# A change to a kernel

A Trainium2 kernel in raw Bass. Each change is traced through the code before it is run; then its result is given, and at the end why.

## The inputs

From the reference program:

~~~python
D_MODEL = 1024
BATCH = 1
SEQ = 256
DEPTH = 2
N_MIXERS = 2
N_GLA_LAYERS = (DEPTH + 1) // 2
N_SB_LAYERS = DEPTH // 2
D_FF = 2816
EPS = 1e-6
GLA_HEADS = 4
GLA_DK = D_MODEL // 2
GLA_DV = D_MODEL
GLA_HK = GLA_DK // GLA_HEADS
GLA_HV = GLA_DV // GLA_HEADS
GLA_GATE_RANK = 16
GLA_GATE_TAU = 16.0
GLA_CHUNK = 64
GLA_IN_COLS = GLA_DK + GLA_DK + GLA_DV + GLA_DV + GLA_GATE_RANK
SB_HEADS = 16
SB_HD = D_MODEL // SB_HEADS
SB_QBLOCK = 128
SB_IN_COLS = 3 * D_MODEL
DEPTH_2 = 1
D_MIX = D_MODEL
D_CONV = D_MIX // 2
D_ATTN = D_MIX - D_CONV
CONV_WIDTH = 3
CONV_GROUPS = 8
HEAD_DIM = 64
V_DIM = 2 * HEAD_DIM
N_HEADS = D_ATTN // V_DIM
Q_WIDTH = N_HEADS * 2 * HEAD_DIM
D_IN = 3 * D_CONV + 2 * Q_WIDTH + N_HEADS * V_DIM
Q_BLOCK = 128
N_EXPERT_GROUPS = 4
EXPERTS_PER_GROUP = 8
TOP_K = 2
D_EXPERT = D_MODEL // 2
_drawn_inputs = setup_inputs
def setup_inputs(seed=0):
    out = dict(first_inputs(seed))
    for name, value in second_inputs(seed + 1).items():
        if name != "x":
            out[name + "_2"] = value
    return out
def setup_inputs(seed=0):
    import zlib
    import numpy as np
    out = dict(_drawn_inputs(seed))
    spreads = {}
    factors = {'conv_out_g_2': 12.511,
     'q_norm_g_2': 4.094,
     'k_norm_g_2': 4.936,
     'lambda_k2_2': 3.907,
     'attn_subln_g_2': 13.408,
     'lambda_q1_2': 2.948,
     'ffn_norm_g_2': 5.352}
    for name, (base, spread) in spreads.items():
        noise = np.random.default_rng([zlib.crc32(name.encode()), seed]).standard_normal(out[name].shape)
        drawn = base * np.exp(spread * noise) if base else spread * noise
        out[name] = __import__('jax').numpy.asarray(drawn.astype(out[name].dtype))
    for name, factor in factors.items():
        out[name] = (out[name] * factor).astype(out[name].dtype)
    return out
~~~

## The kernel

This version passes the check below. Parts that the changes do not touch are left out, as marked.

~~~python
from contextlib import ExitStack
import numpy as np
import concourse.bass as bass
from concourse import mybir
F32 = mybir.dt.float32
F32R = mybir.dt.float32r
I32 = mybir.dt.int32
U32 = mybir.dt.uint32
ALU = mybir.AluOpType
ACT = mybir.ActivationFunctionType
AX = mybir.AxisListType.X
P = 128
TOKENS = 256
TT = TOKENS // P
D = 1024
KD = D // P
EPS = 1e-6
BANK = 512
SLOT = 2048
RING = 3
D_FF = 2816
CHUNK = 256
N_CHUNKS = D_FF // CHUNK
FFN_PIECES = 3 * N_CHUNKS
IN_CHUNKS = 6
IN_PIECES = 2 * IN_CHUNKS
OUT_PIECES = 4
HALF_D = 512
GLA_HEADS, GLA_K, GLA_V, GLA_RANK = 4, 128, 256, 16
GLA_TAU = 16.0
GLA_COLS = IN_CHUNKS * BANK + GLA_RANK
LEVELS = [64, 32, 16, 8, 4, 2, 1]
SB_HEADS, SB_HD = 16, 64
GROUP = 4
SB_GROUPS = SB_HEADS // GROUP
DA_HEADS, DA_HD, DA_V = 4, 64, 128
# ... lines 37 to 40 left out
GROUPS, PER_GROUP, EXPERTS = 4, 8, 32
# ... lines 42 to 47 left out
FIRST_PIECE = {}
_at = 0
for _name, _n in [("ffn0", FFN_PIECES), ("gla_in", IN_PIECES), ("gla_out", OUT_PIECES), ("ffn1", FFN_PIECES),
                  ("ffn2", FFN_PIECES), ("sb_in", IN_PIECES), ("sb_out", OUT_PIECES), ("ffn3", FFN_PIECES),
# ... lines 52 to 58 stand in the diff
        def sb(name, shape, dt=F32):
            return ctx.enter_context(nc.sbuf_tensor(name, shape, dt))
        def sem(name):
            return ctx.enter_context(nc.semaphore(name))
        raw = sb("raw", [P, RING, SLOT])
        high = sb("high", [P, RING, SLOT], F32R)
        low = sb("low", [P, RING, SLOT], F32R)
        hT_high = sb("hT_high", [P, KD, TOKENS], F32R)
        hT_low = sb("hT_low", [P, KD, TOKENS], F32R)
# ... lines 68 to 74 left out
        gain = sb("gain", [P, 2, D])
        square = sb("square", [P, D])
        proj = sb("proj", [P, TT, GLA_COLS])
        stat = sb("stat", [P, 64])
        eps = sb("eps", [P, 1])
        ident = sb("ident", [P, P])
# ... lines 81 to 89 left out
        gkw_high = sb("gkw_high", [P, KD, GLA_RANK], F32R)
        gkw_low = sb("gkw_low", [P, KD, GLA_RANK], F32R)
# ... lines 92 to 103 left out
        psum = ctx.enter_context(nc.psum_tensor("psum", [P, 8, BANK], F32))
        def banks(a, n=1):
            return psum[:, a:a + n, :].rearrange("p b n -> p (b n)")
        Y = [banks(0, 2), banks(2, 2)]
        GU = [banks(4), banks(5)]
        TURN_A = banks(6)
        TURN_X = banks(7)
        conv_rows = nc.dram_tensor("conv_rows", (TOKENS + CONV_W - 1, D_CONV), F32, kind="Internal").ap()
        landed = [sem(f"landed{i}") for i in range(2 * RING)]
# ... lines 113 to 122 stand in the diff
        a_turned, a_high, a_low = sem("a_turned"), sem("a_high"), sem("a_low")
        in_first, in_copied = sem("in_first"), [sem("in_copied0"), sem("in_copied1")]
        g = {n: sem("gla_" + n) for n in ("rank", "rank_sb", "rankT", "rankT_sb", "z", "abs", "ln", "qkT", "q_sb",
                                          "k_sb", "diff", "decay", "scaled", "scores", "kept", "out", "sq", "silu", "summed", "roots")}
        s = {n: sem("sb_" + n) for n in ("qkT", "q_sb", "k_sb", "z", "z_sb", "ln", "sp", "sums", "arg", "exp", "w",
                                         "out", "out_sb", "even")}
        m = {n: sem("mix_" + n) for n in ("u", "zeros", "stored", "shifted", "qk", "qkT", "q_sb", "k_sb", "dots",
# ... lines 130 to 137 left out
        w_in = {"gla_in": t["gla_w_in"][0], "sb_in": t["sb_w_in"][0], "mix_in": t["w_in_2"][0]}
        w_out = {"gla_out": t["gla_w_out"][0], "sb_out": t["sb_w_out"][0], "mix_out": t["w_out_2"][0]}
        ffns = [(t[f"ffn{1 + i % 2}_w_gate"][i // 2], t[f"ffn{1 + i % 2}_w_up"][i // 2],
                 t[f"ffn{1 + i % 2}_w_down"][i // 2]) for i in range(4)]
        gains = [t["ffn1_norm"][0], t["mix_norm"][0], t["ffn2_norm"][0], t["ffn1_norm"][1], t["mix_norm"][1],
                 t["ffn2_norm"][1], t["final_norm"], t["attn_norm_g_2"][0], t["ffn_norm_g_2"][0]]
        TURN_OF_NORM = {0: 0, 1: 1, 2: 3, 3: 4, 4: 5, 5: 7, 7: 8, 8: 10}
        GLA_TURN, SB_TURN, MIX_TURN = 2, 6, 9
        H_ORDER = ["n0", "n1", "gla", "n2", "n3", "n4", "sb", "n5", "n7", "mix", "n8"]
# ... lines 147 to 159 left out
        def piece_loads(sp, p, r, parts):
            slots = RING if p < MOE + RING else 2 * RING
            if p >= RING or not isinstance(r, int):
                sp.wait_ge(split, p - slots + 1 + scales_with(r, 3))
            if p == MOE + RING:
                sp.wait_ge(h_ready, 2 * H_ORDER.index("mix") + TT)
            for dst, src in parts:
                sp.dma_start(dst, src).then_inc(landed_of(p, r)[0], 16)
# ... lines 168 to 176 left out
        def product(pe, psum_out, lhs_high, lhs_low, rhs_high, rhs_low, start, stop=False):
            pe.matmul(psum_out, lhs_high, rhs_high, start=start, stop=False, skip_group_check=True)
            pe.matmul(psum_out, lhs_high, rhs_low, start=False, stop=False, skip_group_check=True)
            return pe.matmul(psum_out, lhs_low, rhs_high, start=False, stop=stop, skip_group_check=True)
        def gate_up_parts(p, w_gate, w_up, half, col):
            dst = raw_of(p).rearrange("p (k n) -> p k n", k=4)
            rows = slice(half * 4 * P, (half + 1) * 4 * P)
            return [(dst[:, :, i * CHUNK:(i + 1) * CHUNK],
                     w[rows, bass.ds(col, CHUNK)].rearrange("(k p) n -> p k n", p=P)) for i, w in enumerate((w_gate, w_up))]
# ... lines 186 to 189 left out
        def in_parts(p, w, half, n):
            dst = raw_of(p).rearrange("p (k n) -> p k n", k=4)
            src = w[half * 4 * P:(half + 1) * 4 * P, n * BANK:(n + 1) * BANK].rearrange("(k p) n -> p k n", p=P)
            return [(dst[:, 2 * i:2 * i + 2, :], src[:, 2 * i:2 * i + 2, :]) for i in range(2)]
        def four_k(buf, p):
            return buf[:, p % RING, :].rearrange("p (k n) -> p k n", k=4)
        def two_k(buf, p):
            return buf[:, p % RING, :].rearrange("p (k n) -> p k n", k=2)
        def ffn_loads(sp, i):
# ... lines 199 to 206 left out
            last = b + FFN_PIECES - 1
            piece_loads(sp, last, 0, down_parts(last, w_down, (N_CHUNKS - 1) * CHUNK))
        def in_loads(sp, name):
            for n in range(IN_CHUNKS):
                for half in range(2):
                    p = FIRST_PIECE[name] + 2 * n + half
                    piece_loads(sp, p, 0, in_parts(p, w_in[name], half, n))
        def out_loads(sp, name):
# ... lines 215 to 277 stand in the diff
                q = p + half
                pe.wait_ge(split, q + 1 + scales_with(r, 3))
                for tt in range(TT):
                    for k in range(4):
                        kk = 4 * half + k
                        tok = slice(tt * P, (tt + 1) * P)
                        ins = product(pe, GU[tt], hT_high[:, kk, tok], hT_low[:, kk, tok], four_k(high, q)[:, k, :],
                                      four_k(low, q)[:, k, :], start=kk == 0, stop=kk == KD - 1)
# ... lines 286 to 291 stand in the diff
                for k in range(2):
# ... lines 293 to 319 stand in the diff
                act.activation(gate[:, tt, :], GU[tt][:, 0:CHUNK], ACT.Silu).then_inc(gate_ready, 1)
        def gate_dve(dve, count):
            for tt in range(TT):
                dve.wait_ge(gate_ready, count + tt + 1 - 2)
                dve.tensor_tensor(act_tok[:, tt, :], gate[:, tt, :], GU[tt][:, CHUNK:2 * CHUNK],
                                  ALU.mult).then_inc(act_ready, 1)
        def flat(buf):
            return buf[:, :, :].rearrange("p k n -> p (k n)")
        def ffn_act(act, i):
            b, done = FIRST_PIECE[f"ffn{i}"], N_CHUNKS * i
# ... lines 330 to 339 left out
        def ffn_dve(dve, i):
            b, done = FIRST_PIECE[f"ffn{i}"], N_CHUNKS * i
            def chunk(p, r, number):
# ... lines 343 to 346 left out
                dve.tensor_tensor(flat(aT_low), TURN_A, flat(aT_high).bitcast(F32), ALU.subtract).then_inc(a_low, 1)
                split_piece(dve, p + 2, r)
            chunk(b + 2, 0, done + 1)
# ... lines 350 to 375 stand in the diff
                round_piece(act, b + 2 * n + 3)
# ... lines 377 to 406 stand in the diff
        def out_dve(dve, name):
# ... lines 408 to 419 left out
        grank = area.take(TT * GLA_RANK)
# ... lines 421 to 423 left out
        STEPS = [P] + LEVELS
# ... lines 425 to 439 stand in the diff
                ins = pe.transpose(TURN_X[0:GLA_RANK, tt * P:(tt + 1) * P], grank[:, tt * GLA_RANK:(tt + 1) * GLA_RANK],
                                   ident[:, :])
            ins.then_inc(g["rankT"], 1)
            for w, off in ((2, 0), (4, 512)):
                for hd in range(GLA_HEADS):
                    for tt in range(TT):
                        dst = banks(w, 2)[:, hd * TOKENS + tt * P:hd * TOKENS + (tt + 1) * P]
# ... lines 447 to 477 left out
            for hd in range(GLA_HEADS):
# ... lines 479 to 482 left out
                cols = slice(hd * GLA_V, (hd + 1) * GLA_V)
                pe.matmul(Y[0][:, cols], diag(0), v(0), start=hd % 2 == 0, stop=True, skip_group_check=True)
                pe.matmul(Y[1][:, cols], diag(1), v(1), start=hd % 2 == 0, stop=False, skip_group_check=True)
# ... lines 486 to 495 stand in the diff
                c = slice(hd * TOKENS, (hd + 1) * TOKENS)
                ins = act.activation(gabs[:, c], banks(0, 2)[:, c], ACT.Abs, bias=bgk[:, hd:hd + 1])
# ... lines 498 to 500 left out
            act.activation(glog, gabs, ACT.Ln, bias=ones[:, 0:1]).then_inc(g["ln"], 1)
            act.activation(gq, banks(2, 2), ACT.Copy, scale=float(GLA_K) ** -0.5).then_inc(g["q_sb"], 1)
            for n, B in enumerate(STEPS):
# ... lines 504 to 509 left out
                act.activation(gek.rearrange("p (m n) -> p m n", **w), v[:, :, 0:B], ACT.Exp,
                               scale=-1.0 / GLA_TAU).then_inc(g["decay"], 1)
            act.wait_ge(g["out"], 1)
            for tt in range(TT):
                act.activation((square[:, :], gdiff)[tt], Y[tt], ACT.Square).then_inc(g["sq"], 1)
            for tt in range(TT):
                act.activation(gsilu[tt], proj[:, tt, 2048:3072], ACT.Silu).then_inc(g["silu"], 1)
# ... lines 517 to 523 stand in the diff
            split_piece(dve, FIRST_PIECE["gla_out"] + 2)
            dve.wait_ge(g["rankT"], 1)
            dve.tensor_copy(grankT[0:GLA_RANK, :], TURN_X[0:GLA_RANK, 0:TOKENS]).then_inc(g["rankT_sb"], 1)
# ... lines 527 to 568 left out
            for tt in range(TT):
                for hd in range(GLA_HEADS):
                    c, n = slice(hd * GLA_V, (hd + 1) * GLA_V), 24 + 4 * tt + hd
                    ins = dve.scalar_tensor_tensor(h[:, tt, c], Y[tt][:, c], stat[:, n:n + 1], gla_gain[:, :],
                                                   ALU.mult, ALU.mult)
# ... lines 574 to 580 stand in the diff
            src = banks(2 + 2 * (n % 2), 2)
# ... lines 582 to 602 left out
        def turn_columns(pe, dst, off, tiles, signal):
            for k in range(tiles):
                for tt in range(TT):
                    ins = pe.transpose(dst[:, k * TOKENS + tt * P:k * TOKENS + (tt + 1) * P],
# ... lines 607 to 613 stand in the diff
            pe.wait_ge(s["q_sb"], 1)
# ... lines 615 to 636 left out
            for gr in range(SB_GROUPS):
# ... lines 638 to 654 left out
                w, dst = sz[gr % 2], banks(6 + gr % 2)
                for i in range(GROUP):
# ... lines 657 to 660 left out
                    to = dst[:, TOKENS + i * SB_HD:TOKENS + (i + 1) * SB_HD]
                    pe.matmul(to, w[:, c * TOKENS + P:(c + 1) * TOKENS], v0, start=False, stop=False,
                              skip_group_check=True)
# ... lines 664 to 671 stand in the diff
            act.wait_ge(s["qkT"], 1)
            act.activation(sq_T, banks(0, 4), ACT.Copy, scale=float(SB_HD) ** -0.5).then_inc(s["q_sb"], 1)
            def softplus_tail(gr):
# ... lines 675 to 680 left out
                act.activation(v, v, ACT.Ln, bias=ones[:, 0:1]).then_inc(s["ln"], 1)
            softplus_tail(0)
            for gr in range(SB_GROUPS):
                if gr + 1 < SB_GROUPS:
# ... lines 685 to 691 stand in the diff
            split_piece(dve, FIRST_PIECE["sb_out"] + 2)
# ... lines 693 to 706 left out
                dve.tensor_tensor(late_part(v), late_part(v), mask, ALU.mult).then_inc(s["sp"], 1)
            copy_z(0)
            softplus(0)
            for gr in range(SB_GROUPS):
# ... lines 711 to 723 left out
                for tt in range(TT):
                    last = gr == SB_GROUPS - 1
                    ins = dve.tensor_copy(h[:, tt, gr * TOKENS:(gr + 1) * TOKENS], src[:, tt * TOKENS:(tt + 1) * TOKENS])
                    if last:
# ... lines 728 to 734 stand in the diff
        mdot = [area.take(2 * 3 * P) for _ in range(2)]
# ... lines 736 to 747 left out
            return proj[:, :, off:off + n]
# ... lines 749 to 755 stand in the diff
            pe.wait_ge(m["q_sb"], 1)
            pe.wait_ge(m["k_sb"], 1)
            def dots(hd):
                if hd >= 2:
                    pe.wait_ge(m["dots_sb"], hd - 1)
                for c in range(2):
                    rows, at, dst = slice(DA_HD * c, DA_HD * (c + 1)), hd * TOKENS, banks(2 * (hd % 2) + c)
# ... lines 763 to 768 left out
            for hd in range(DA_HEADS):
# ... lines 770 to 781 left out
# ... lines 782 to 789 stand in the diff
            wait_proj(act, "mix_in")
            act.activation(by_tile(msquare), both(QK, 2 * D_CONV), ACT.Square).then_inc(m["qk_sq"], 1)
            act.wait_ge(m["qk_sum"], 1)
            act.activation(stat[:, 0:32], stat[:, 32:64], ACT.Sqrt, scale=1.0 / DA_HD, bias=eps[:, :]).then_inc(m["qk_root"], 1)
# ... lines 794 to 797 left out
            def softmax(hd):
                act.wait_ge(m["bias"], hd + 1)
                for tt, lo, hi in ((0, 0, P), (1, P, 3 * P)):
                    for c in range(2):
                        at, col = c * 3 * P, 8 * (hd % 2) + 2 * tt + c
                        ins = act.activation(mexp[hd % 2][:, at + lo:at + hi], mdot[hd % 2][:, at + lo:at + hi], ACT.Exp,
                                             bias=stat[:, 4 + col:5 + col], accum_out=stat[:, 16 + col:17 + col])
                ins.then_inc(m["exp"], 1)
            softmax(0)
            for hd in range(DA_HEADS):
# ... lines 808 to 810 left out
                act.activation(maT[hd % 2], banks(4 + hd % 2)[:, 0:3 * P], ACT.Copy).then_inc(m["aT_sb"], 1)
# ... lines 812 to 814 left out
            act.activation(square[:, :], banks(6, 2), ACT.Square).then_inc(m["sq"], 1)
# ... lines 816 to 822 stand in the diff
            split_piece(dve, FIRST_PIECE["mix_out"] + 2)
            wait_proj(dve, "mix_in")
            dve.tensor_tensor(both(XC, D_CONV), both(XC, D_CONV), both(CG, D_CONV), ALU.mult).then_inc(m["u"], 1)
            dve.wait_ge(m["qk_sq"], 1)
            dve.tensor_reduce(stat[:, 32:64], msquare.rearrange("p (a n) -> p a n", n=DA_HD), AX, ALU.add).then_inc(m["qk_sum"], 1)
# ... lines 828 to 857 left out
                dve.tensor_scalar(stat[:, 4 + at:8 + at], stat[:, 32 + at:36 + at], -1.0, None, ALU.mult).then_inc(m["bias"], 1)
# ... lines 859 to 883 left out
            for tt in range(TT):
# ... lines 885 to 888 left out
                for hd in range(DA_HEADS):
                    c = slice(hd * DA_V, (hd + 1) * DA_V)
                    n = 16 + 4 * tt + hd
# ... lines 892 to 898 stand in the diff
# ... lines 899 to 902 left out
            for dst, src in loads:
                pool.dma_start(dst, src.partition_broadcast(P)).then_inc(mix_loaded, 16)
# ... lines 905 to 941 left out
        count, rank = counts[:, 0:EXPERTS], counts[:, EXPERTS:]
# ... lines 943 to 952 left out
# ... lines 953 to 959 stand in the diff
        XT = hT_high[:, :, 0:P]
# ... lines 961 to 966 left out
        def route_dve(dve, step):
# ... lines 968 to 1053 left out
            dve.tensor_copy(plan_f[:, 1:1 + EXPERTS], iota[:, 0:EXPERTS])
# ... lines 1055 to 1064 stand in the diff
                                  router_high[:, k, :], router_low[:, k, :], start=tt == 0 and k == 0)
# ... lines 1066 to 1282 left out
        def moe_dve(dve, step):
# ... lines 1284 to 1339 left out
            for tt in range(TT):
                dve.tensor_tensor(x[:, tt, :], Y[tt], x[:, tt, :], ALU.add).then_inc(final, 1)
# ... lines 1342 to 1360 stand in the diff
            out_loads(sp, "sb_out")
# ... lines 1362 to 1372 stand in the diff
                sp.dma_start(out[0, tt * P:(tt + 1) * P, :], x[:, tt, :]).then_inc(stored_out, 16)
            sp.wait_ge(stored_out, TT * 16)
        @block.gpsimd
        def _(pool):
            n_steps = [0]
            def step(ins):
                n_steps[0] += 1
                ins.then_inc(pool_step, 1)
                pool.wait_ge(pool_step, n_steps[0])
# ... lines 1382 to 1415 left out
            for k in range(2, 9):
                if k - 2 != 6:
                    pool.wait_ge(h_ready, 2 * H_ORDER.index(f"n{k - 2}") + 2)
# ... lines 1419 to 1430 stand in the diff
            n_steps = [0]
            def step(ins):
                n_steps[0] += 1
                ins.then_inc(act_step, 1)
                act.wait_ge(act_step, n_steps[0])
# ... lines 1436 to 1472 stand in the diff
            n_steps = [0]
            def step(ins):
                n_steps[0] += 1
                ins.then_inc(dve_step, 1)
# ... lines 1477 to 1532 stand in the diff
        "sb_w_out", "final_norm", "attn_norm_g_2", "w_in_2", "conv_w_2", "conv_out_g_2", "q_norm_g_2", "k_norm_g_2",
# ... lines 1534 to 1549 left out
~~~

## The check

Each version is built for the chip and then run in the instruction-level simulator with its race detector on. The run must end, and the outputs must be finite and agree with the reference within bounds. A version can fail by a data race, a semaphore race, a deadlock, NaN or inf, wrong values, a read of memory that it has not written, or a refusal by the build. The simulator fills memory that was never written with NaN and refuses most reads of bytes that still belong to an earlier tile.

## Change 1, to the kernel above

~~~diff
--- before.py
+++ after.py
@@ -52,7 +52,6 @@
                   ("mix_in", IN_PIECES), ("mix_out", OUT_PIECES), ("experts", 0)]:
     FIRST_PIECE[_name] = _at
     _at += _n
-STOP = None
 def build(nc, t, out):
     ctx = ExitStack()
     with ctx:
@@ -113,10 +112,11 @@
         rounded, split, used = sem("rounded"), sem("split"), sem("used")
         consts = sem("consts")
         pool_step, dve_step, act_step = sem("pool_step"), sem("dve_step"), sem("act_step")
-        x_loaded, gain_loaded = sem("x_loaded"), [sem("gain_loaded0"), sem("gain_loaded1")]
+        x_loaded, gain_loaded = [sem("x_loaded0"), sem("x_loaded1")], [sem("gain_loaded0"), sem("gain_loaded1")]
         small_loaded, mix_loaded = sem("small_loaded"), sem("mix_loaded")
         small_high, small_low = sem("small_high"), sem("small_low")
         x_ready, squares, h_ready = sem("x_ready"), sem("squares"), sem("h_ready")
+        y_first = sem("y_first")
         roots, eps_set = sem("roots"), sem("eps_set")
         turned, turn_high, turn_low = sem("turned"), sem("turn_high"), sem("turn_low")
         gu_first, gate_ready, act_ready = sem("gu_first"), sem("gate_ready"), sem("act_ready")
@@ -215,63 +215,99 @@
             for j in range(OUT_PIECES):
                 p = FIRST_PIECE[name] + j
                 piece_loads(sp, p, 0, down_parts(p, w_out[name], j * 2 * P))
-        def norm_dve(dve, step, k, scale, last_piece):
-            for tt in range(TT):
-                if k == 0:
-                    dve.wait_ge(x_loaded, 16)
-                elif k != 7:
-                    dve.wait_ge(used, last_piece + 1)
-                    dve.scalar_tensor_tensor(x[:, tt, :], Y[tt], scale, x[:, tt, :], ALU.mult,
-                                             ALU.add).then_inc(x_ready, 1)
-            dve.wait_ge(roots, k + 1)
-            step(dve.reciprocal(stat[:, 4:6], stat[:, 2:4]))
-            for tt in range(TT):
+        X_COUNT = {1: 0, 2: 2, 3: 4, 4: 6, 5: 8, 6: 10, 8: 14}
+        Y_COUNT = {1: 0, 2: 1, 3: 2, 4: 3, 5: 4, 6: 5, 8: 6}
+        def x_count(k, tt):
+            if k == 7:
+                return X_COUNT[6] + 2 * tt + 2
+            return X_COUNT[k] + (2 * tt if k == 6 else tt) + 1
+        def add_y(dve, k, tt, scale, last_piece):
+            if tt == 0:
+                dve.wait_ge(y_first, Y_COUNT[k] + 1)
+            else:
+                dve.wait_ge(used, last_piece + 1)
+            dve.scalar_tensor_tensor(x[:, tt, :], Y[tt], scale, x[:, tt, :], ALU.mult, ALU.add).then_inc(x_ready, 1)
+        def scale_x(dve, step, k, tt):
+            dve.wait_ge(roots, 2 * k + tt + 1)
+            step(dve.reciprocal(stat[:, 4 + tt:5 + tt], stat[:, 2 + tt:3 + tt]))
+            if tt == 0:
                 dve.wait_ge(gain_loaded[k % 2], 16 * (k // 2 + 1))
-                to = x if k == 6 else h
-                if k != 0 and k != 7:
-                    dve.wait_ge(x_ready, X_COUNT[k] + tt + 1)
-                dve.scalar_tensor_tensor(to[:, tt, :], x[:, tt, :], stat[:, 4 + tt:5 + tt], gain[:, k % 2, :], ALU.mult,
-                                         ALU.mult).then_inc(x_ready if k == 6 else h_ready, 1)
-        X_COUNT = {1: 0, 2: 2, 3: 4, 4: 6, 5: 8, 6: 10, 8: 14}
+            if k:
+                dve.wait_ge(x_ready, x_count(k, tt))
+            to = x if k == 6 else h
+            dve.scalar_tensor_tensor(to[:, tt, :], x[:, tt, :], stat[:, 4 + tt:5 + tt], gain[:, k % 2, :], ALU.mult,
+                                     ALU.mult).then_inc(x_ready if k == 6 else h_ready, 1)
+        def norm_dve(dve, step, k, scale=1.0, last_piece=None):
+            n = TURN_OF_NORM[k]
+            if k:
+                add_y(dve, k, 0, scale, last_piece)
+            scale_x(dve, step, k, 0)
+            if k:
+                add_y(dve, k, 1, scale, last_piece)
+            turn_dve(dve, n, 0)
+            scale_x(dve, step, k, 1)
+            turn_dve(dve, n, 1)
+        def norm_6_7_dve(dve, step, last_piece):
+            n = TURN_OF_NORM[7]
+            add_y(dve, 6, 0, 0.5, last_piece)
+            scale_x(dve, step, 6, 0)
+            add_y(dve, 6, 1, 0.5, last_piece)
+            scale_x(dve, step, 7, 0)
+            scale_x(dve, step, 6, 1)
+            turn_dve(dve, n, 0)
+            scale_x(dve, step, 7, 1)
+            turn_dve(dve, n, 1)
+        def root(act, k, tt):
+            if k == 0:
+                act.wait_ge(x_loaded[tt], 16)
+            else:
+                act.wait_ge(x_ready, x_count(k, tt))
+            if 2 * k + tt:
+                act.wait_ge(squares, 2 * k + tt)
+            act.activation(square[:, :], x[:, tt, :], ACT.Square, accum_out=stat[:, tt:tt + 1]).then_inc(squares, 1)
+            act.wait_ge(squares, 2 * k + tt + 1)
+            act.activation(stat[:, 2 + tt:3 + tt], stat[:, tt:tt + 1], ACT.Sqrt, scale=1.0 / D,
+                           bias=eps[:, :]).then_inc(roots, 1)
         def norm_act(act, k):
-            for tt in range(TT):
-                if k == 0:
-                    act.wait_ge(x_loaded, 16)
-                elif k == 7:
-                    act.wait_ge(x_ready, 12 + tt + 1)
-                else:
-                    act.wait_ge(x_ready, X_COUNT[k] + tt + 1)
-                if 2 * k + tt:
-                    act.wait_ge(squares, 2 * k + tt)
-                act.activation(square[:, :], x[:, tt, :], ACT.Square,
-                               accum_out=stat[:, tt:tt + 1]).then_inc(squares, 1)
-            if k == 0:
-                act.wait_ge(eps_set, 1)
-            act.wait_ge(squares, 2 * k + TT)
-            act.activation(stat[:, 2:4], stat[:, 0:2], ACT.Sqrt, scale=1.0 / D, bias=eps[:, :]).then_inc(roots, 1)
-        def turn_pe(pe, n, who):
-            if n == 0:
+            act.wait_ge(eps_set, 1)
+            act.activation(stat[:, 60:61], eps[:, :], ACT.Sqrt)
+            if k == 6:
+                root(act, 6, 0)
+                root(act, 7, 0)
+                root(act, 6, 1)
+                turn_act(act, TURN_OF_NORM[7], 0)
+                root(act, 7, 1)
+                turn_act(act, TURN_OF_NORM[7], 1)
+                return
+            for tt in range(TT):
+                root(act, k, tt)
+                turn_act(act, TURN_OF_NORM[k], tt)
+        def turn_pe(pe, n, who, tt):
+            if n == 0 and tt == 0:
                 pe.wait_ge(consts, 1)
-            for tt in range(TT):
-                pe.wait_ge(h_ready, 2 * H_ORDER.index(who) + (TT if who in ("sb", "mix") else tt + 1))
-                for k in range(KD):
-                    dst = psum[:, 4 + k // 2, (k % 2) * TOKENS + tt * P:(k % 2) * TOKENS + (tt + 1) * P]
-                    ins = pe.transpose(dst, h[:, tt, k * P:(k + 1) * P], ident[:, :])
-                    if tt == TT - 1 and k % 2:
-                        ins.then_inc(turned, 1)
-        def turn_bank(buf, j):
-            return buf[:, 2 * j:2 * j + 2, :].rearrange("p k n -> p (k n)")
-        def turn_act(act, n):
-            for j in range(4):
-                act.wait_ge(turned, 4 * n + j + 1)
-                act.activation(turn_bank(hT_high, j), banks(4 + j), ACT.Copy).then_inc(turn_high, 1)
-        def turn_dve(dve, n):
-            for j in range(4):
-                dve.wait_ge(turn_high, 4 * n + j + 1)
-                dve.tensor_tensor(turn_bank(hT_low, j), banks(4 + j), turn_bank(hT_high, j).bitcast(F32),
+            pe.wait_ge(h_ready, 2 * H_ORDER.index(who) + tt + 1)
+            for k in range(KD):
+                ins = pe.transpose(psum[:, 4 + 2 * tt + k // 4, (k % 4) * P:(k % 4 + 1) * P], h[:, tt, k * P:(k + 1) * P],
+                                   ident[:, :])
+                if k % 4 == 3:
+                    ins.then_inc(turned, 1)
+        def turn_bank(buf, tt, j):
+            return buf[:, 4 * j:4 * j + 4, tt * P:(tt + 1) * P]
+        def bank_of_turn(tt, j):
+            return banks(4 + 2 * tt + j).rearrange("p (k n) -> p k n", n=P)
+        def turn_act(act, n, tt):
+            for j in range(2):
+                act.wait_ge(turned, 4 * n + 2 * tt + j + 1)
+                act.activation(turn_bank(hT_high, tt, j), bank_of_turn(tt, j), ACT.Copy).then_inc(turn_high, 1)
+        def turn_dve(dve, n, tt):
+            for j in range(2):
+                dve.wait_ge(turn_high, 4 * n + 2 * tt + j + 1)
+                dve.tensor_tensor(turn_bank(hT_low, tt, j), bank_of_turn(tt, j), turn_bank(hT_high, tt, j).bitcast(F32),
                                   ALU.subtract).then_inc(turn_low, 1)
-        def clear_Y(pe):
-            for b in range(4):
+        def turned_tile(pe, n, tt):
+            pe.wait_ge(turn_low, 4 * n + 2 * tt + 2)
+        def clear_Y(pe, of=range(4)):
+            for b in of:
                 pe.matmul(banks(b), zero_r[:, 0:P], zero_r[:, :], start=True, stop=True, skip_group_check=True)
         def gate_up_pe(pe, p, r, done_first):
             for half in range(2):
@@ -286,6 +322,22 @@
                     if half == 1 and tt == 0:
                         ins.then_inc(done_first, 1)
                 ins.then_inc(used, 1)
+        def first_gate_up_pe(pe, b, n, who):
+            for tt in range(TT):
+                turn_pe(pe, n, who, tt)
+                clear_Y(pe, (2 * tt, 2 * tt + 1))
+                turned_tile(pe, n, tt)
+                for half in range(2):
+                    q, tok = b + half, slice(tt * P, (tt + 1) * P)
+                    pe.wait_ge(split, q + 1)
+                    for k in range(4):
+                        kk = 4 * half + k
+                        ins = product(pe, GU[tt], hT_high[:, kk, tok], hT_low[:, kk, tok], four_k(high, q)[:, k, :],
+                                      four_k(low, q)[:, k, :], start=kk == 0, stop=kk == KD - 1)
+                    if tt == 1:
+                        ins.then_inc(used, 1)
+                    elif half == 1:
+                        ins.then_inc(gu_first, 1)
         def act_turn_pe(pe, count):
             for tt in range(TT):
                 pe.wait_ge(act_ready, count + tt + 1 - 2)
@@ -293,27 +345,27 @@
                     ins = pe.transpose(TURN_A[:, k * TOKENS + tt * P:k * TOKENS + (tt + 1) * P],
                                        act_tok[:, tt, k * P:(k + 1) * P], ident[:, :])
             ins.then_inc(a_turned, 1)
-        def down_pe(pe, p, r, count_a):
+        def down_pe(pe, p, r, count_a, last=False):
             pe.wait_ge(a_low, count_a)
             pe.wait_ge(split, p + 1 + scales_with(r, 3))
-            for k in range(2):
-                for tt in range(TT):
+            for tt in range(TT):
+                for k in range(2):
                     for n in range(2):
                         tok, cols = slice(tt * P, (tt + 1) * P), slice(n * BANK, (n + 1) * BANK)
                         ins = product(pe, Y[tt][:, cols], aT_high[:, k, tok], aT_low[:, k, tok],
                                       two_k(high, p)[:, k, cols], two_k(low, p)[:, k, cols], start=False)
+                if last and tt == 0:
+                    ins.then_inc(y_first, 1)
             ins.then_inc(used, 1)
-        def ffn_pe(pe, i, turn):
+        def ffn_pe(pe, i, turn, who):
             b, done = FIRST_PIECE[f"ffn{i}"], N_CHUNKS * i
-            clear_Y(pe)
-            pe.wait_ge(turn_low, 4 * (turn + 1))
-            gate_up_pe(pe, b, 0, gu_first)
+            first_gate_up_pe(pe, b, turn, who)
             act_turn_pe(pe, 2 * (done + 1))
             with pe.Fori(0, N_CHUNKS - 1) as c:
                 gate_up_pe(pe, b + 2, c, gu_first)
                 down_pe(pe, b + 4, c, c + (done + 1))
                 act_turn_pe(pe, c * 2 + 2 * (done + 2))
-            down_pe(pe, b + FFN_PIECES - 1, 0, done + N_CHUNKS)
+            down_pe(pe, b + FFN_PIECES - 1, 0, done + N_CHUNKS, last=True)
         def gate_act(act, first, second):
             for tt, (counter, value) in enumerate(((gu_first, first), (used, second))):
                 act.wait_ge(counter, value)
@@ -350,26 +402,33 @@
             with dve.Fori(0, N_CHUNKS - 1) as c:
                 chunk(b + 5, c, c + (done + 2))
         IN_ORDER = ["gla_in", "sb_in", "mix_in"]
-        def in_pe(pe, name, turn):
+        def in_pe(pe, name, turn, who, between=lambda n: None):
             b, done = FIRST_PIECE[name], IN_CHUNKS * IN_ORDER.index(name)
-            pe.wait_ge(turn_low, 4 * (turn + 1))
-            for n in range(IN_CHUNKS):
+            def products(n, half, tt):
+                q = b + 2 * n + half
+                pe.wait_ge(split, q + 1)
+                for k in range(4):
+                    kk, tok = 4 * half + k, slice(tt * P, (tt + 1) * P)
+                    ins = product(pe, banks(2 * (n % 3) + tt), hT_high[:, kk, tok], hT_low[:, kk, tok],
+                                  four_k(high, q)[:, k, :], four_k(low, q)[:, k, :], start=kk == 0, stop=kk == KD - 1)
+                if tt == 1:
+                    ins.then_inc(used, 1)
+                elif half == 1:
+                    ins.then_inc(in_first, 1)
+            for tt in range(TT):
+                turn_pe(pe, turn, who, tt)
+                turned_tile(pe, turn, tt)
+                for half in range(2):
+                    products(0, half, tt)
+            for n in range(1, IN_CHUNKS):
+                between(n)
                 if n >= 3:
                     for c in in_copied:
                         pe.wait_ge(c, done + n - 2)
                 for half in range(2):
-                    q = b + 2 * n + half
-                    pe.wait_ge(split, q + 1)
                     for tt in range(TT):
-                        for k in range(4):
-                            kk, tok = 4 * half + k, slice(tt * P, (tt + 1) * P)
-                            ins = product(pe, banks(2 * (n % 3) + tt), hT_high[:, kk, tok], hT_low[:, kk, tok],
-                                          four_k(high, q)[:, k, :], four_k(low, q)[:, k, :], start=kk == 0,
-                                          stop=kk == KD - 1)
-                        if half == 1 and tt == 0:
-                            ins.then_inc(in_first, 1)
-                    ins.then_inc(used, 1)
-        def in_act(act, name):
+                        products(n, half, tt)
+        def in_act(act, name, between=lambda n: None):
             b, done = FIRST_PIECE[name], IN_CHUNKS * IN_ORDER.index(name)
             for n in range(IN_CHUNKS):
                 round_piece(act, b + 2 * n + 2)
@@ -377,30 +436,40 @@
                 act.wait_ge(in_first, done + n + 1)
                 act.activation(proj[:, 0, n * BANK:(n + 1) * BANK], banks(2 * (n % 3)),
                                ACT.Copy).then_inc(in_copied[0], 1)
-        def in_dve(dve, name):
+                between(n)
+        def in_dve(dve, name, between=lambda n: None):
             b = FIRST_PIECE[name]
             for n in range(IN_CHUNKS):
                 split_piece(dve, b + 2 * n + 2)
                 split_piece(dve, b + 2 * n + 3)
                 dve.wait_ge(used, b + 2 * n + 2)
                 dve.tensor_copy(proj[:, 1, n * BANK:(n + 1) * BANK], banks(2 * (n % 3) + 1)).then_inc(in_copied[1], 1)
+                between(n)
         def wait_proj(eng, name):
             for c in in_copied:
                 eng.wait_ge(c, IN_CHUNKS * (IN_ORDER.index(name) + 1))
-        def out_pe(pe, name, turn):
+        def out_pe(pe, name, turn, who):
             b = FIRST_PIECE[name]
-            pe.wait_ge(turn_low, 4 * (turn + 1))
-            for j in range(OUT_PIECES):
+            def products(j, tt):
                 p = b + j
                 pe.wait_ge(split, p + 1)
                 for k in range(2):
-                    for tt in range(TT):
-                        for n in range(2):
-                            tok, cols = slice(tt * P, (tt + 1) * P), slice(n * BANK, (n + 1) * BANK)
-                            ins = product(pe, Y[tt][:, cols], hT_high[:, 2 * j + k, tok], hT_low[:, 2 * j + k, tok],
-                                          two_k(high, p)[:, k, cols], two_k(low, p)[:, k, cols],
-                                          start=j == 0 and k == 0, stop=j == OUT_PIECES - 1 and k == 1)
-                ins.then_inc(used, 1)
+                    for n in range(2):
+                        tok, cols = slice(tt * P, (tt + 1) * P), slice(n * BANK, (n + 1) * BANK)
+                        ins = product(pe, Y[tt][:, cols], hT_high[:, 2 * j + k, tok], hT_low[:, 2 * j + k, tok],
+                                      two_k(high, p)[:, k, cols], two_k(low, p)[:, k, cols],
+                                      start=j == 0 and k == 0, stop=j == OUT_PIECES - 1 and k == 1)
+                if tt == 1:
+                    ins.then_inc(used, 1)
+                elif j == OUT_PIECES - 1:
+                    ins.then_inc(y_first, 1)
+            for tt in range(TT):
+                turn_pe(pe, turn, who, tt)
+                turned_tile(pe, turn, tt)
+                products(0, tt)
+            for j in range(1, OUT_PIECES):
+                for tt in range(TT):
+                    products(j, tt)
         def out_act(act, name):
             for j in range(3, 6):
                 round_piece(act, FIRST_PIECE[name] + j)
@@ -425,15 +494,17 @@
         def pairs(v, B):
             return v.rearrange("p (m n) -> p m n", n=2 * B)
         def gla_pe(pe):
-            pe.wait_ge(small_low, 1)
-            pe.wait_ge(turn_low, 4 * 2)
-            for tt in range(TT):
-                for k in range(KD):
-                    tok = slice(tt * P, (tt + 1) * P)
-                    ins = product(pe, TURN_A[:, tt * GLA_RANK:(tt + 1) * GLA_RANK], hT_high[:, k, tok], hT_low[:, k, tok],
-                                  gkw_high[:, k, :], gkw_low[:, k, :], start=tt == 0 and k == 0)
-            ins.then_inc(g["rank"], 1)
-            in_pe(pe, "gla_in", 1)
+            def rank(n):
+                if n != 1:
+                    return
+                pe.wait_ge(small_low, 1)
+                for tt in range(TT):
+                    for k in range(KD):
+                        tok = slice(tt * P, (tt + 1) * P)
+                        ins = product(pe, TURN_A[:, tt * GLA_RANK:(tt + 1) * GLA_RANK], hT_high[:, k, tok], hT_low[:, k, tok],
+                                      gkw_high[:, k, :], gkw_low[:, k, :], start=tt == 0 and k == 0)
+                ins.then_inc(g["rank"], 1)
+            in_pe(pe, "gla_in", 1, "n1", rank)
             wait_proj(pe, "gla_in")
             pe.wait_ge(g["rank_sb"], 1)
             for tt in range(TT):
@@ -486,10 +557,13 @@
                 ins = pe.matmul(Y[1][:, cols], gcross[:, hd * P:(hd + 1) * P], v(0), start=False, stop=True,
                                 skip_group_check=True)
             ins.then_inc(g["out"], 1)
-            turn_pe(pe, GLA_TURN, "gla")
-            out_pe(pe, "gla_out", GLA_TURN)
+            out_pe(pe, "gla_out", GLA_TURN, "gla")
         def gla_act(act, step):
-            in_act(act, "gla_in")
+            def rank(n):
+                if n == 0:
+                    act.wait_ge(g["rank"], 1)
+                    act.activation(grank, TURN_A[:, 0:TT * GLA_RANK], ACT.Copy).then_inc(g["rank_sb"], 1)
+            in_act(act, "gla_in", rank)
             round_piece(act, FIRST_PIECE["gla_out"] + 2)
             act.wait_ge(g["z"], 1)
             for hd in range(GLA_HEADS):
@@ -517,7 +591,8 @@
             act.wait_ge(g["summed"], 1)
             act.activation(stat[:, 16:24], stat[:, 8:16], ACT.Sqrt, scale=1.0 / GLA_V,
                            bias=eps[:, :]).then_inc(g["roots"], 1)
-            turn_act(act, GLA_TURN)
+            for tt in range(TT):
+                turn_act(act, GLA_TURN, tt)
             out_act(act, "gla_out")
         def gla_dve(dve, step):
             in_dve(dve, "gla_in")
@@ -574,7 +649,8 @@
                 step(ins)
                 dve.wait_ge(g["silu"], tt + 1)
                 dve.tensor_tensor(h[:, tt, :], h[:, tt, :], gsilu[tt], ALU.mult).then_inc(h_ready, 1)
-            turn_dve(dve, GLA_TURN)
+            for tt in range(TT):
+                turn_dve(dve, GLA_TURN, tt)
             out_dve(dve, "gla_out")
         def keep(dve, n):
             dve.wait_ge(g["scores"], n + 1)
@@ -607,7 +683,7 @@
                                        proj[:, tt, off + k * P:off + (k + 1) * P], ident[:, :])
             ins.then_inc(signal, 1)
         def sb_pe(pe):
-            in_pe(pe, "sb_in", 5)
+            in_pe(pe, "sb_in", 5, "n4")
             wait_proj(pe, "sb_in")
             turn_columns(pe, banks(0, 4), 0, KD, s["qkT"])
             turn_columns(pe, banks(4, 4), D, KD, s["qkT"])
@@ -664,8 +740,7 @@
                     at = GROUP * TOKENS + c * P
                     ins = pe.matmul(to, w[:, at:at + P], v1, start=False, stop=True, skip_group_check=True)
                 ins.then_inc(s["out"], 1)
-            turn_pe(pe, SB_TURN, "sb")
-            out_pe(pe, "sb_out", SB_TURN)
+            out_pe(pe, "sb_out", SB_TURN, "sb")
         def sb_act(act, step):
             in_act(act, "sb_in")
             round_piece(act, FIRST_PIECE["sb_out"] + 2)
@@ -685,7 +760,8 @@
                     softplus_tail(gr + 1)
                 act.wait_ge(s["arg"], gr + 1)
                 act.activation(sz[gr % 2], sz[gr % 2], ACT.Exp).then_inc(s["exp"], 1)
-            turn_act(act, SB_TURN)
+            for tt in range(TT):
+                turn_act(act, SB_TURN, tt)
             out_act(act, "sb_out")
         def sb_dve(dve, step):
             in_dve(dve, "sb_in")
@@ -728,7 +804,8 @@
                         ins.then_inc(h_ready, 1)
                 if not last:
                     ins.then_inc(s["out_sb"], 1)
-            turn_dve(dve, SB_TURN)
+            for tt in range(TT):
+                turn_dve(dve, SB_TURN, tt)
             out_dve(dve, "sb_out")
         area = Area()
         mqT, mkT = area.take(1024), area.take(1024)
@@ -749,7 +826,7 @@
         def by_tile(v):
             return v.rearrange("p (a n) -> p a n", a=TT)
         def mix_pe(pe):
-            in_pe(pe, "mix_in", 8)
+            in_pe(pe, "mix_in", 8, "n7")
             pe.wait_ge(m["qk"], 1)
             turn_columns(pe, banks(0, 2), QK, DA_HEADS, m["qkT"])
             turn_columns(pe, banks(2, 2), QK + D_CONV, DA_HEADS, m["qkT"])
@@ -782,8 +859,7 @@
                 pe.matmul(banks(7)[:, col], a[:, P:2 * P], v0, start=hd == 0, stop=False, skip_group_check=True)
                 ins = pe.matmul(banks(7)[:, col], a[:, 2 * P:], v1, start=False, stop=True, skip_group_check=True)
             ins.then_inc(m["out"], 1)
-            turn_pe(pe, MIX_TURN, "mix")
-            out_pe(pe, "mix_out", MIX_TURN)
+            out_pe(pe, "mix_out", MIX_TURN, "mix")
         def mix_act(act, step):
             in_act(act, "mix_in")
             round_piece(act, FIRST_PIECE["mix_out"] + 2)
@@ -816,7 +892,8 @@
             act.wait_ge(m["sum"], 1)
             act.activation(stat[:, 32:48], stat[:, 0:16], ACT.Sqrt, scale=8.0 / D_CONV, bias=eps[:, :])
             act.activation(stat[:, 48:56], stat[:, 16:24], ACT.Sqrt, scale=1.0 / DA_V, bias=eps[:, :]).then_inc(m["root"], 1)
-            turn_act(act, MIX_TURN)
+            for tt in range(TT):
+                turn_act(act, MIX_TURN, tt)
             out_act(act, "mix_out")
         def mix_dve(dve, step):
             in_dve(dve, "mix_in")
@@ -892,7 +969,8 @@
                     ins = dve.scalar_tensor_tensor(h[:, tt, D_CONV + hd * DA_V:D_CONV + (hd + 1) * DA_V],
                                                    banks(6 + tt)[:, c], stat[:, n:n + 1], sub_gain, ALU.mult, ALU.mult)
                 ins.then_inc(h_ready, 1)
-            turn_dve(dve, MIX_TURN)
+            for tt in range(TT):
+                turn_dve(dve, MIX_TURN, tt)
             out_dve(dve, "mix_out")
         def mix_pool(pool, step):
             pool.wait_ge(x_ready, X_COUNT[5] + 2)
@@ -953,7 +1031,7 @@
         plan_f, plan = take(1 + ITEMS), take(1 + ITEMS, I32)
         y_high, y_low = flat(hT_low)[:, 0:D], flat(hT_low)[:, D:2 * D]
         spread = flat(aT_low)[:, 0:TOKENS]
-        ROUTE = banks(6)
+        ROUTE = banks(0)
         CNT = TT * (GROUPS + EXPERTS)
         SLOT_ROWS = banks(7)
         experts = [t[f"w_exp_{n}_2"].rearrange("o g e k n -> (o g e) k n") for n in ("gate", "up", "down")]
@@ -1055,10 +1133,10 @@
             step(dve.tensor_scalar(plan_f[:, 0:1], over_to[:, EXPERTS - 1:EXPERTS], EXPERTS - 1.0, None, ALU.add))
             dve.tensor_copy(plan, plan_f).then_inc(e["plan"], 1)
         def route_pe(pe):
-            turn_pe(pe, TURN_OF_NORM[8], "n8")
-            pe.wait_ge(turn_low, 4 * (TURN_OF_NORM[8] + 1))
             n = GROUPS + EXPERTS
             for tt in range(TT):
+                turn_pe(pe, TURN_OF_NORM[8], "n8", tt)
+                turned_tile(pe, TURN_OF_NORM[8], tt)
                 for k in range(KD):
                     tok = slice(tt * P, (tt + 1) * P)
                     ins = product(pe, ROUTE[:, tt * n:(tt + 1) * n], hT_high[:, k, tok], hT_low[:, k, tok],
@@ -1342,19 +1420,11 @@
         block = ctx.enter_context(nc.Block())
         @block.sync
         def _(sp):
-            sp.dma_start(x[:, :, :], t["x"][0].rearrange("(a p) n -> p a n", p=P)).then_inc(x_loaded, 16)
+            for tt in range(TT):
+                sp.dma_start(x[:, tt, :], t["x"][0, tt * P:(tt + 1) * P, :]).then_inc(x_loaded[tt], 16)
             ffn_loads(sp, 0)
-            if STOP == "ffn0":
-                for half in range(2):
-                    piece_loads(sp, 33+half, 0, in_parts(33+half, w_in["gla_in"], half, 0))
-                return
             in_loads(sp, "gla_in")
             out_loads(sp, "gla_out")
-            if STOP == "gla":
-                b = FIRST_PIECE["ffn1"]
-                for half in range(2):
-                    piece_loads(sp, b + half, 0, gate_up_parts(b + half, ffns[1][0], ffns[1][1], half, 0))
-                return
             ffn_loads(sp, 1)
             ffn_loads(sp, 2)
             in_loads(sp, "sb_in")
@@ -1362,11 +1432,6 @@
             ffn_loads(sp, 3)
             in_loads(sp, "mix_in")
             out_loads(sp, "mix_out")
-            if STOP == "mix":
-                b = FIRST_PIECE["experts"]
-                for half in range(2):
-                    piece_loads(sp, b + half, 0, gate_up_parts(b + half, ffns[1][0], ffns[1][1], half, 0))
-                return
             moe_sp(sp)
             for tt in range(TT):
                 sp.wait_ge(final, tt + 1)
@@ -1419,12 +1484,9 @@
                 else:
                     pool.wait_ge(x_ready, 14)
                 pool.dma_start(gain[:, k % 2, :], gains[k].partition_broadcast(P)).then_inc(gain_loaded[k % 2], 16)
-                if STOP == "gla" and k == 3: return
-                if STOP == "ffn0" and k == 2: return
                 if k == 7:
                     mix_pool(pool, step)
             mix_conv_pool(pool, step)
-            if STOP == "mix": return
             moe_pool(pool, step)
         @block.scalar
         def _(act):
@@ -1436,37 +1498,23 @@
             round_piece(act, 0)
             round_piece(act, 1)
             norm_act(act, 0)
-            turn_act(act, 0)
             ffn_act(act, 0)
             norm_act(act, 1)
-            if STOP == "ffn0": return
             act.wait_ge(small_loaded, 96)
             act.activation(flat(router_high), flat(router), ACT.Copy)
             act.activation(flat(gkw_high), flat(gkw), ACT.Copy).then_inc(small_high, 1)
-            turn_act(act, 1)
-            act.wait_ge(g["rank"], 1)
-            act.activation(grank, TURN_A[:, 0:TT * GLA_RANK], ACT.Copy).then_inc(g["rank_sb"], 1)
             gla_act(act, step)
             norm_act(act, 2)
-            if STOP == "gla": return
-            turn_act(act, TURN_OF_NORM[2])
             ffn_act(act, 1)
             norm_act(act, 3)
-            turn_act(act, TURN_OF_NORM[3])
             ffn_act(act, 2)
             norm_act(act, 4)
-            turn_act(act, TURN_OF_NORM[4])
             sb_act(act, step)
             norm_act(act, 5)
-            turn_act(act, TURN_OF_NORM[5])
             ffn_act(act, 3)
             norm_act(act, 6)
-            norm_act(act, 7)
-            turn_act(act, TURN_OF_NORM[7])
             mix_act(act, step)
             norm_act(act, 8)
-            if STOP == "mix": return
-            turn_act(act, TURN_OF_NORM[8])
             moe_act(act)
         @block.vector
         def _(dve):
@@ -1477,56 +1525,34 @@
                 dve.wait_ge(dve_step, n_steps[0])
             split_piece(dve, 0)
             split_piece(dve, 1)
-            norm_dve(dve, step, 0, 0, None)
-            turn_dve(dve, 0)
+            norm_dve(dve, step, 0)
             ffn_dve(dve, 0)
             norm_dve(dve, step, 1, 0.5, FIRST_PIECE["gla_in"] - 1)
-            if STOP == "ffn0": return
             dve.wait_ge(small_high, 1)
             dve.tensor_tensor(flat(router_low), flat(router), flat(router_high).bitcast(F32), ALU.subtract)
             dve.tensor_tensor(flat(gkw_low), flat(gkw), flat(gkw_high).bitcast(F32), ALU.subtract).then_inc(small_low, 1)
-            turn_dve(dve, 1)
             gla_dve(dve, step)
             norm_dve(dve, step, 2, 1.0, FIRST_PIECE["ffn1"] - 1)
-            if STOP == "gla": return
-            turn_dve(dve, TURN_OF_NORM[2])
             ffn_dve(dve, 1)
             norm_dve(dve, step, 3, 0.5, FIRST_PIECE["ffn2"] - 1)
-            turn_dve(dve, TURN_OF_NORM[3])
             ffn_dve(dve, 2)
             norm_dve(dve, step, 4, 0.5, FIRST_PIECE["sb_in"] - 1)
-            turn_dve(dve, TURN_OF_NORM[4])
             sb_dve(dve, step)
             norm_dve(dve, step, 5, 1.0, FIRST_PIECE["ffn3"] - 1)
-            turn_dve(dve, TURN_OF_NORM[5])
             ffn_dve(dve, 3)
-            norm_dve(dve, step, 6, 0.5, FIRST_PIECE["mix_in"] - 1)
-            norm_dve(dve, step, 7, 0, None)
-            turn_dve(dve, TURN_OF_NORM[7])
+            norm_6_7_dve(dve, step, FIRST_PIECE["mix_in"] - 1)
             mix_dve(dve, step)
             norm_dve(dve, step, 8, 1.0, FIRST_PIECE["experts"] - 1)
-            if STOP == "mix": return
-            turn_dve(dve, TURN_OF_NORM[8])
             moe_dve(dve, step)
         @block.tensor
         def _(pe):
-            turn_pe(pe, 0, "n0")
-            ffn_pe(pe, 0, 0)
-            if STOP == "ffn0": return
-            turn_pe(pe, 1, "n1")
+            ffn_pe(pe, 0, 0, "n0")
             gla_pe(pe)
-            if STOP == "gla": return
-            turn_pe(pe, TURN_OF_NORM[2], "n2")
-            ffn_pe(pe, 1, TURN_OF_NORM[2])
-            turn_pe(pe, TURN_OF_NORM[3], "n3")
-            ffn_pe(pe, 2, TURN_OF_NORM[3])
-            turn_pe(pe, TURN_OF_NORM[4], "n4")
+            ffn_pe(pe, 1, TURN_OF_NORM[2], "n2")
+            ffn_pe(pe, 2, TURN_OF_NORM[3], "n3")
             sb_pe(pe)
-            turn_pe(pe, TURN_OF_NORM[5], "n5")
-            ffn_pe(pe, 3, TURN_OF_NORM[5])
-            turn_pe(pe, TURN_OF_NORM[7], "n7")
+            ffn_pe(pe, 3, TURN_OF_NORM[5], "n5")
             mix_pe(pe)
-            if STOP == "mix": return
             moe_pe(pe)
 _INS = ["x", "ffn1_norm", "ffn1_w_gate", "ffn1_w_up", "ffn1_w_down", "mix_norm", "ffn2_norm", "ffn2_w_gate",
         "ffn2_w_up", "ffn2_w_down", "gla_w_in", "gla_w_gk2", "gla_b_gk", "gla_o_norm", "gla_w_out", "sb_w_in",
~~~

### Trace

1. The diff in order.
- `STOP` and its early returns go.
- `x_loaded` becomes two semaphores; `y_first` is new.
- `norm_dve` and `norm_act` work tile by tile with their turns inside. Norms 6 and 7 interleave through `norm_6_7_dve` and a `k == 6` branch of `norm_act`, built on `root`, `scale_x` and `add_y`. They touch `squares`, `roots`, `x_ready`, `h_ready` and `stat` columns 0:6 and 60.
- Turns use banks 4,5 for tile 0 and 6,7 for tile 1, with two increments per tile.
- `first_gate_up_pe` is new. `down_pe` loops tile first and increments `y_first`.
- `in_pe` and `out_pe` start tile by tile. The rank product moves to `between(1)`, bank 6.
- GLA, SB and mix pass their turn to `out_pe`; sb and mix now wait per tile.
- `ROUTE` moves to bank 0. `x` loads as two DMAs. The engine blocks are rewired.

2. x load. Each half increments its own `x_loaded[tt]` to 16, and `root` waits on `x_loaded[tt]` before squaring that tile. DVE reads x only after `roots` reaches 1 or 2, which follows. Closed for both tiles.

3. Does `add_y` wait for the right product? `y_first` grows by one per producer: ffn0 1, gla_out 2, ffn1 3, ffn2 4, sb_out 5, ffn3 6, mix_out 7. `Y_COUNT[k] + 1` gives 1, 2, 3, 4, 5, 6, and 7 for k=8. The increment sits on the last tile-0 product, and the Trainium skill's TensorE page says matmuls complete in program order. DVE then reads banks 0,1 while PE writes 2,3: different banks.

4. PSUM overlap in `first_gate_up_pe`. For tile 0, transposes go to banks 4,5 and `clear_Y` clears 0,1. Both follow `h_ready`, which follows `add_y` of tile 0 on DVE. `turned_tile` waits `turn_low` 4n+2, so ACT and DVE have left banks 4,5 before `GU[0]` (bank 4) is written. For tile 1, transposes go to 6,7 and 2,3 are cleared after `h_ready` for tile 1, hence after `add_y` of tile 1. `GU[1]` is bank 5, already released.

5. `in_pe`. Trip n=0 writes banks 0 and 1 after tile 0 is normalised; both belong to `Y[0]`, already added. n=1 writes 2,3 after both tiles are turned. n=2 writes 4,5, released. n=3 returns to 0,1 after waiting both `in_copied` at done+1. n=5 waits done+3. `in_first` gets one increment per n. The rank product at n=1 writes bank 6 after `turned_tile` for tile 1. Its `small_low` wait is met because DVE runs that subtraction before `gla_dve`, and ACT produces `small_high` after `norm_act(act, 1)`. ACT waits for `g["rank"]` after copying n=0, which does not block PE before rank. No cycle.

6. `out_pe`. Can the per-tile wait for sb let PE transpose an unfinished tile? In the last group the tt=0 copy increments `h_ready` first, and the earlier groups' tile-0 columns precede it on DVE. The other copy reads bank 7 while the turn writes 4,5. For mix, tile 0's increment comes at the end of its own tt trip; lines 885 to 888 are left out. Nothing printed conflicts: tile 1 reads `banks(6 + tt)`, bank 7.

7. `x_ready`. Norms 1 to 5 bring it to 10. `norm_6_7_dve` gives 11 for `add_y(6,0)`, 12 for `scale_x(6,0)`, 13 for `add_y(6,1)`, 14 for `scale_x(6,1)`. `x_count` returns 11 and 13 for k=6, and 12 and 14 for k=7. These match, and norm 8 starts from 14 as `X_COUNT[8]` says.

8. Do `squares` and `roots` match in the same interleaving? `root` waits `squares` at `2 * k + tt`, increments once, waits `2 * k + tt + 1`, and then increments `roots` once.
- k=0, tt=0: no first wait, squares 1, roots 1.
- k=0, tt=1: wait 1, squares 2, roots 2.
- k=3, tt=0: wait 6, squares 7, roots 7.
- k=5, tt=1: wait 11, squares 12, roots 12.
- k=6 branch, `root(act, 6, 0)`: wait 12, squares 13, roots 13.
- Next, `root(act, 7, 0)`: `x_ready` 12 arrives from DVE, then `act.wait_ge(squares, 14)` while squares is 13.

9. Can anything else raise `squares` to 14? The next increment in printed code is in `root(act, 7, 0)` itself, behind the wait, and `root(act, 6, 1)` is later on ACT's own queue. The other printed Square activations increment `g["sq"]`, `m["qk_sq"]` and `m["sq"]`. The earlier code used the same 2k+tt numbering with two increments per norm, in consecutive order, so no stray increment was part of its count. ACT stops here on every schedule.

10. The other engines follow. DVE does `add_y(6,0)`, `scale_x(6,0)` on roots 13, and `add_y(6,1)`. Then `scale_x(7,0)` waits roots at 2*7+0+1 = 15, while roots is 13. PE is in `in_pe("mix_in")`, waiting `h_ready` for n7 tile 0. Pool cannot get `x_ready` 14 for gain 8. SP stops for ring space. The ring of waits closes on ACT.

11. Is a race met before norm 6? The dummy Sqrt writes `stat[:, 60:61]` after `eps_set`. The mix statistics in columns 32:64 are written by DVE after ACT's later increments, so that pair is ordered. The one-column `stat` entries are rewritten by ACT only after a fresh `x_ready`, which follows DVE's previous reads. `hT` tile writes follow PE transposes queued behind the old readers. Nothing printed opens a hazard earlier.

12. `ROUTE` at bank 0 is written after `h_ready` for n8 tile 0, so after Y[0] is read. It is not reached in any case.

13. Weighing: tile counts, banks and `y_first` close, and the interleaved norm 6/7 order contradicts the linear `2 * k + tt` thresholds. The stop is certain and depends on no timing. The forecast is a run that never ends, with ACT at `squares` ≥ 14 holding 13 and DVE at `roots` ≥ 15 holding 13.

Verdict before the run: it deadlocks (chance of passing: 3 in 100).

### Result

The version deadlocked.

~~~text
DeadlockException: Deadlock detected!
simulate(): machine quiescent with 25 timeline(s) still parked — deadlock:
  core 0 I-1397: parked on SemWait { wait: SyncWait { sync_type: semaphore, id: 122, ant_name: Some("squares"), wait_mode: sem_ge_imm, wait_value: Some(14), wait_reg: None }, receive_overhead_ns: 8 }
  core 0 I-2295: parked on SemWait { wait: SyncWait { sync_type: semaphore, id: 125, ant_name: Some("roots"), wait_mode: sem_ge_imm, wait_value: Some(15), wait_reg: None }, receive_overhead_ns: 7 }
  core 0 I-382: parked on SemWait { wait: SyncWait { sync_type: semaphore, id: 107, ant_name: Some("split"), wait_mode: sem_ge_imm, wait_value: Some(167), wait_reg: None }, receive_overhead_ns: 0 }
  core 0 I-4839: parked on SemWait { wait: SyncWait { sync_type: semaphore, id: 123, ant_name: Some("h_ready"), wait_mode: sem_ge_imm, wait_value: Some(17), wait_reg: None }, receive_overhead_ns: 29 }
[cut]
~~~

## Trying a fix

Step 8 found this fault: `squares` 14 is its ACT wait in `root(act, 7, 0)`, and `roots` 15 is step 10's DVE wait. `h_ready` 17 is PE's n7 wait; `split` 167 is downstream. Both linear formulas must follow the interleaved order.

~~~diff
--- before.py
+++ after.py
@@ -222,4 +222,6 @@
                 return X_COUNT[6] + 2 * tt + 2
             return X_COUNT[k] + (2 * tt if k == 6 else tt) + 1
+        def roots_before(k, tt):
+            return 12 + 2 * tt + k - 6 if k in (6, 7) else 2 * k + tt
         def add_y(dve, k, tt, scale, last_piece):
             if tt == 0:
@@ -229,5 +231,5 @@
             dve.scalar_tensor_tensor(x[:, tt, :], Y[tt], scale, x[:, tt, :], ALU.mult, ALU.add).then_inc(x_ready, 1)
         def scale_x(dve, step, k, tt):
-            dve.wait_ge(roots, 2 * k + tt + 1)
+            dve.wait_ge(roots, roots_before(k, tt) + 1)
             step(dve.reciprocal(stat[:, 4 + tt:5 + tt], stat[:, 2 + tt:3 + tt]))
             if tt == 0:
@@ -263,8 +265,8 @@
             else:
                 act.wait_ge(x_ready, x_count(k, tt))
-            if 2 * k + tt:
-                act.wait_ge(squares, 2 * k + tt)
+            if roots_before(k, tt):
+                act.wait_ge(squares, roots_before(k, tt))
             act.activation(square[:, :], x[:, tt, :], ACT.Square, accum_out=stat[:, tt:tt + 1]).then_inc(squares, 1)
-            act.wait_ge(squares, 2 * k + tt + 1)
+            act.wait_ge(squares, roots_before(k, tt) + 1)
             act.activation(stat[:, 2 + tt:3 + tt], stat[:, tt:tt + 1], ACT.Sqrt, scale=1.0 / D,
                            bias=eps[:, :]).then_inc(roots, 1)
~~~

The four roots now wait for `squares` 12, 13, 14 and 15, and DVE waits for `roots` 13, 14, 15 and 16 in the same order. Norm 8 still starts at 16. The `x_ready` counts and the two gain loads already fit that order. What remains is code never reached: norm 8 and the experts, where `ROUTE` in bank 0 likely shares space with a cleared `Y[0]`. A pass is likelier than not. Chance of passing: 68 in 100.

The patched version passed the check.

The run confirms that the four new numbers fit the interleaved norms 6 and 7 and that norm 8 and the experts then finish. The code that the first run never reached was more than the forecast names: it also held the mixer's products, from `mix_in` to `mix_out`, and most of the interleaved norms 6 and 7, and these finish too. It does not test one hunk alone, and the patched version was not run on a chip. The patch cures the fault and gives up no overlap; no other printed place needs it. The forecast's worry over `ROUTE` and a cleared `Y[0]` was a guess at left-out lines, and the check found no fault there.

## Why change 1 failed

A threshold must count only increments that can precede it, in the order in which the incrementing engine issues them. The rule comes from the code: ACT's queue is in order. Before the change, norm 6 ran fully before norm 7, with one Sqrt per norm and `roots` waited at `k + 1`, so the linear counts were met. A chip would hang too; the Trainium skill's page on debugging hangs names unsatisfiable semaphore waits as a cause.

The trace in hindsight. Steps 8 and 9 decided it, and step 10 holds for the engines that follow. SP's parked `split` wait fits step 10 as well: 169 - 3 + 1, a piece inside `mix_in`, which starts at 164.

Step 6 leaned on left-out lines for the sb source bank and for the start of the mix tile loop. Step 11's claim that nothing earlier races rests only on printed lines. The stop shows that the run reached norm 6 on that schedule. The patched version, which keeps the rest of the change, ran through the later per-tile waits and `ROUTE` in bank 0 in the simulator.

To carry over. When steps that share a counting semaphore are interleaved in a new order, recount each wait threshold in the new issue order on every engine that waits on it, since a formula such as `2 * k + tt` encodes the old order.
